# A change to a kernel

A Trainium2 kernel in raw Bass for eight cores. Each change is traced through the code before it is run; then its result is given, and at the end why.

## The inputs

From the reference program:

~~~python
D_MODEL = 1024
BATCH = 8
SEQ = 4096
DEPTH = 1
MEM_LEN = 256
N_MLSTM_HEADS = 4
MLSTM_HEAD_DIM = 128
MLSTM_WIDTH = N_MLSTM_HEADS * MLSTM_HEAD_DIM
CONV_WIDTH = 4
MLSTM_CHUNK = 128
N_DIFF_HEADS = 4
DIFF_QK_DIM = 64
DIFF_V_DIM = 2 * DIFF_QK_DIM
DIFF_WIDTH = N_DIFF_HEADS * DIFF_V_DIM
Q_BLOCK = 128
N_MEM_HEADS = 4
MEM_HEAD_DIM = 128
MEM_WIDTH = N_MEM_HEADS * MEM_HEAD_DIM
MIX_WIDTH = MLSTM_WIDTH + DIFF_WIDTH + MEM_WIDTH
IN_WIDTHS = (MLSTM_WIDTH, MLSTM_WIDTH, MLSTM_WIDTH,
             2 * N_DIFF_HEADS * DIFF_QK_DIM, 2 * N_DIFF_HEADS * DIFF_QK_DIM, DIFF_WIDTH, DIFF_WIDTH,
             MEM_WIDTH, MEM_WIDTH)
IN_WIDTH = 4608
NORM_EPS = 1e-6
def setup_inputs(seed: int = 0) -> dict:
    key = jax.random.key(seed)
    ks = jax.random.split(key, 24)
    nrm = jax.random.normal
    f32 = jnp.float32
    H = N_MLSTM_HEADS
    b_i = 0.1 * nrm(ks[10], (DEPTH, H), f32)
    b_f = 3.0 + 3.0 * jax.random.uniform(ks[11], (DEPTH, H), f32)
    return {
        'x': nrm(ks[0], (BATCH, SEQ, D_MODEL), f32),
        'mem': nrm(ks[1], (BATCH, MEM_LEN, D_MODEL), f32),
        'norm_g': 1.0 + 0.02 * nrm(ks[2], (DEPTH, D_MODEL), f32),
        'w_in': nrm(ks[3], (DEPTH, D_MODEL, IN_WIDTH), f32) * D_MODEL ** -0.5,
        'conv_w': nrm(ks[4], (DEPTH, CONV_WIDTH, MLSTM_WIDTH), f32) * CONV_WIDTH ** -0.5,
        'conv_b': 0.01 * nrm(ks[5], (DEPTH, MLSTM_WIDTH), f32),
        'wq_m': nrm(ks[6], (DEPTH, H, MLSTM_HEAD_DIM, MLSTM_HEAD_DIM), f32) * MLSTM_HEAD_DIM ** -0.5,
        'wk_m': nrm(ks[7], (DEPTH, H, MLSTM_HEAD_DIM, MLSTM_HEAD_DIM), f32) * MLSTM_HEAD_DIM ** -0.5,
        'wv_m': nrm(ks[8], (DEPTH, H, MLSTM_HEAD_DIM, MLSTM_HEAD_DIM), f32) * MLSTM_HEAD_DIM ** -0.5,
        'w_if': nrm(ks[9], (DEPTH, 3 * MLSTM_WIDTH, 2 * H), f32) * (3 * MLSTM_WIDTH) ** -0.5,
        'b_if': jnp.concatenate([b_i, b_f], axis=-1),
        'mnorm_g': 1.0 + 0.02 * nrm(ks[12], (DEPTH, MLSTM_WIDTH), f32),
        'skip_m': 1.0 + 0.02 * nrm(ks[13], (DEPTH, MLSTM_WIDTH), f32),
        'lam_q1': 0.1 * nrm(ks[14], (DEPTH, DIFF_QK_DIM), f32),
        'lam_k1': 0.1 * nrm(ks[15], (DEPTH, DIFF_QK_DIM), f32),
        'lam_q2': 0.1 * nrm(ks[16], (DEPTH, DIFF_QK_DIM), f32),
        'lam_k2': 0.1 * nrm(ks[17], (DEPTH, DIFF_QK_DIM), f32),
        'dnorm_g': 1.0 + 0.02 * nrm(ks[18], (DEPTH, DIFF_WIDTH), f32),
        'mem_norm_g': 1.0 + 0.02 * nrm(ks[19], (DEPTH, D_MODEL), f32),
        'w_mem_kv': nrm(ks[20], (DEPTH, D_MODEL, 2 * MEM_WIDTH), f32) * D_MODEL ** -0.5,
        'w_out': nrm(ks[21], (DEPTH, MIX_WIDTH, D_MODEL), f32) * MIX_WIDTH ** -0.5,
        'final_g': 1.0 + 0.02 * nrm(ks[22], (D_MODEL,), f32),
    }
~~~

## The kernel

This version passes the check below. Parts that the changes do not touch are left out, as marked.

~~~python
import math
from contextlib import ExitStack
import numpy as np
import concourse.bass as bass
import concourse.mybir as mybir
from concourse.bass_utils import run_bass_kernel_spmd
F32 = mybir.dt.float32
BF16 = mybir.dt.bfloat16
AF = mybir.ActivationFunctionType
ALU = mybir.AluOpType
S_LEN = 4096
D = 1024
NT = 32
# ... lines 14 to 18 left out
def build_nc():
    nc = bass.Bass("TRN2", target_bir_lowering=False)
    def din(name, shape):
        return nc.dram_tensor(name, shape, F32, kind="ExternalInput").ap()
# ... lines 23 to 38 left out
    with ExitStack() as top:
        def sbuf(es, name, shape, dt):
            return es.enter_context(nc.sbuf_tensor(name, shape, dt))
        def sem(name):
            return top.enter_context(nc.semaphore(name))
        psw = top.enter_context(nc.psum_tensor("psw", [128, 4096], F32))
        ps = [psw[:, 512 * i:512 * (i + 1)] for i in range(8)]
        cstt = sbuf(top, "cstt", [128, 512], F32)
        ident, triu, m1c, ones_f = (cstt[:, 128 * i:128 * (i + 1)] for i in range(4))
# ... lines 48 to 67 left out
def norm_stage(nc, top, sbuf, sem, ps, cst_d, par_d, wkv_v, win_v, mem_d, x_d, cstt, part,
               mask_bf, ones_bf, ident_bf, kmT, vm1, hT, wm_bf):
    NTILE = 2 + NT
# ... lines 71 to 75 left out
    with ExitStack() as es, nc.Block() as block:
# ... lines 77 to 149 left out
        def _(pe):
            pe.wait_ge(n_const, 1)
            for k in range(NTILE):
                pe.wait_ge(n_xn, k + 1)
                for half in range(2):
                    if k >= 4:
                        pe.wait_ge(n_ev, 2 * (k - 4) + half + 1)
                    psb = ps[2 * (k % 4) + half][:].bitcast(BF16)
                    for j in range(4):
                        c = 4 * half + j
                        t = pe.transpose(out=psb[:, j * 128:(j + 1) * 128], in_=xnb[k % 3][:, c * 128:(c + 1) * 128],
                                         identity=ident_bf[:])
                    t.then_inc(n_tr, 1)
            pe.wait_ge(n_wkv, 128)
            for h in range(4):
                if h < 2:
                    pe.wait_ge(n_ev, 2 * 30 + h + 1)
                else:
                    pe.wait_ge(n_kmev, h - 1)
                for c in range(8):
                    m = pe.matmul(ps[4 + h % 2][:, 0:256], lhsT=wkv_bf[:, c, h * 128:(h + 1) * 128], rhs=memT[:, c, :],
                                  start=c == 0, stop=c == 7, skip_group_check=True)
                m.then_inc(n_km, 1)
            for mt in range(2):
                pe.wait_ge(n_ev, 2 * 31 + mt + 1)
                for c in range(8):
                    m = pe.matmul(ps[6 + mt][:], lhsT=memT[:, c, mt * 128:(mt + 1) * 128], rhs=wkv_bf[:, c, 512:1024],
                                  start=c == 0, stop=c == 7, skip_group_check=True)
                m.then_inc(n_vm, 1)
def mlstm_stage(nc, sbuf, sem, ps, psw, wqkv_d, wif_d, cstt, part, ident_bf, xmy, hT, wm_bf):
    ident, triu, m1c, ones_f = (cstt[:, 128 * i:128 * (i + 1)] for i in range(4))
    NR = 3
    CX = 4
    m_w, m_halo, m_init = sem("m_w"), sem("m_halo"), sem("m_init")
    m_rot = sem("m_rot")
    m_free = [sem("m_free%d" % i) for i in range(NR)]
    m_conv, m_xcv = sem("m_conv"), sem("m_xcv")
    m_wt, m_wtc, m_mg, m_mgc = sem("m_wt"), sem("m_wtc"), sem("m_mg"), sem("m_mgc")
    m_gate, m_gtok = sem("m_gate"), sem("m_gtok")
    g_v, g_a, g_p = sem("g_v"), sem("g_a"), sem("g_p")
    l_s, l_mask, l_ab, l_up = sem("l_s"), sem("l_mask"), sem("l_ab"), sem("l_up")
# ... lines 191 to 207 stand in the diff
    def freed(kind):
        return m_free[use[kind] % NR]
    def nth(kind):
        return use[kind] // NR + 1
    with ExitStack() as es, nc.Block() as block:
        wqkv = sbuf(es, "wqkv", [128, 3, 4, 128], BF16)
        wif_bf = sbuf(es, "wif_bf", [128, 12, 8], BF16)
        mg = sbuf(es, "mg", [128, 2, 4, 8], BF16)
        xcv = sbuf(es, "xcv", [128, 4, S_LEN], BF16)
        gsc = sbuf(es, "gsc", [128, 1536], F32)
        tgb = [gsc[:, 512 * i:512 * (i + 1)].rearrange("p (h d) -> p h d", d=128) for i in range(3)]
        rows = gsc[:, 0:896].rearrange("p (i t) -> p i t", t=128)
        gsp = gsc[:, 896:1152].rearrange("p (i t) -> p i t", t=128)
        Gtok = gsc[:, 1152:1408].rearrange("p (c g) -> p c g", g=8)
        GIr, GFr, LF, Fp, U_, W2_, TH_ = [rows[:, i, :] for i in range(7)]
        colsb = sbuf(es, "colsb", [128, 8], F32)
        rowt = sbuf(es, "rowt", [1, 4, 128], F32)
        Ebc = sbuf(es, "Ebc", [128, 128], F32)
        Wt = sbuf(es, "Wt", [128, 2, 128], F32)
        qTb = [wm_bf[:, 4 * i:4 * i + 4, 0:512] for i in range(2)]
        kTb = [sbuf(es, "kT%d" % i, [128, 4, 512], BF16) for i in range(2)]
        zsb = [sbuf(es, "zs%d" % i, [128, 4, 512], BF16) for i in range(2)]
        wT = kTb[0][:].rearrange("p h t -> p (h t)")[:, 0:1536].rearrange("p (i e) -> p i e", e=128)
        caccb = [zsb[0][:].rearrange("p h t -> p (h t)").bitcast(F32)[:, 512 * i:512 * (i + 1)] for i in range(2)]
        ktb = [sbuf(es, "kt%d" % i, [128, 4, 128], BF16) for i in range(2)]
        V2b = [sbuf(es, "V2_%d" % i, [128, 4, 129], BF16) for i in range(3)]
        sqkb = [sbuf(es, "sqk%d" % i, [128, 4, 128], BF16) for i in range(2)]
        Cn = sbuf(es, "Cn", [128, 4, 129], F32)
        Cnbb = [sbuf(es, "Cnb%d" % i, [128, 4, 129], BF16) for i in range(2)]
        hsb = [sbuf(es, "hs%d" % i, [128, 4, 128], F32) for i in range(3)]
        smb = [sbuf(es, "sm%d" % i, [128, 64], F32) for i in range(2)]
        mhalf = sbuf(es, "mhalf", [128, 4], F32)
        AB = [ps[4], ps[5]]
        UP = [ps[6], ps[7]]
        ABv = psw[:, 2048:3072].rearrange("p (h x) -> p h x", x=256)[:, :, 0:129]
        UPv = psw[:, 3072:4096].rearrange("p (h x) -> p h x", x=256)[:, :, 0:129]
        def col(i):
            return colsb[:, i:i + 1]
        def xcol(t0, n):
            return slice(CX + t0, CX + t0 + n)
        def tok(c):
            return slice(c * 128, (c + 1) * 128)
        def tin(c):
            return slice((c % 4) * 128, (c % 4 + 1) * 128)
        def den_of(c):
            return smb[c % 2][:, 0:4]
        def e2_of(c):
            return smb[c % 2][:, 4:8]
        def mv_of(c):
            return smb[c % 2][:, 48:56].rearrange("p (h t) -> p h t", t=2)
        def rstd_of(c):
            return smb[c % 2][:, 56:60]
        def nmr_of(c):
            return smb[c % 2][:, 60:64]
        @block.gpsimd
        def _(pool):
            for j in range(3):
                pool.dma_start(out=wqkv[:, j, :, :], in_=wqkv_d[j].rearrange("h d e -> d h e")).then_inc(m_w, 16)
            pool.dma_start(out=wif_bf[:], in_=wif_d.rearrange("(j p) g -> p j g", p=128)).then_inc(m_w, 16)
            pool.memset(xmy[:, :, 0:CX], 0.0).then_inc(m_halo, 1)
            pool.memset(mhalf[:], -0.5)
            pool.memset(Cn[:], 0.0)
            pool.memset(Cnbb[0][:], 0.0).then_inc(m_init, 1)
            def skip_x(c):
                pool.wait_ge(m_rot, use[("k", c)] + 1)
                pool.tensor_tensor(out=xcv[:, :, tok(c)], in0=xcv[:, :, tok(c)],
                                   in1=part[:, SK:SK + 4].unsqueeze(2).to_broadcast([128, 4, 128]), op=ALU.mult).then_inc(l_xs, 1)
            def weight_column(c):
                pool.wait_ge(g_v, 16)
                if c >= 3:
                    pool.wait_ge(l_ab, c - 2)
                pool.tensor_copy(out=V2b[c % 3][:, :, 128], in_=Wt[:, 0, 4 * c:4 * c + 4]).then_inc(l_wc, 1)
            def scale(c):
                pool.wait_ge(l_ag, 4 * c + 4)
                pool.wait_ge(l_den, 3 * c + 3)
                if c >= 2:
                    pool.wait_ge(l_ln, 4 * (c - 1))
                pool.tensor_tensor(out=rstd_of(c), in0=mv_of(c)[:, :, 1], in1=e2_of(c), op=ALU.add).then_inc(l_rstd, 1)
                pool.wait_ge(l_rstd, 2 * c + 1)
                pool.tensor_tensor(out=rstd_of(c), in0=rstd_of(c), in1=mhalf[:], op=ALU.pow).then_inc(l_rstd, 1)
# ... lines 288 to 294 stand in the diff
                weight_column(c)
            for c in range(NT):
                skip_x(c)
                if c < NT - 2:
                    weight_column(c + 2)
                if c >= 2:
                    gate_out(c - 2)
                scale(c)
            gate_out(NT - 2)
            gate_out(NT - 1)
        @block.tensor
        def _(pe):
            def take(kind):
                if nth(kind) > 1:
                    pe.wait_ge(freed(kind), nth(kind) - 1)
                return bank(kind)
            def ready(kind):
                pe.wait_ge(freed(kind), nth(kind))
            def project(kind, lhs, rhs):
                o = take(kind)
                for c in range(8):
                    m = pe.matmul(o[:], lhsT=lhs(c), rhs=rhs(c), start=c == 0, stop=c == 7, skip_group_check=True)
                m.then_inc(m_rot, 1)
            def front_block(b, h):
                cols = slice(b * 512, (b + 1) * 512)
                pe.wait_ge(m_xcv, 4 * b + h + 1)
                o = take(("q", 4 * b + h))
                pe.matmul(o[:], lhsT=wqkv[:, 0, h, :], rhs=xcv[:, h, cols], start=True, stop=True,
                          skip_group_check=True).then_inc(m_rot, 1)
# ... lines 324 to 334 stand in the diff
                        src = xcv[:, h, tok(c)] if j == 1 else xmy[:, h, xcol(c * 128, 128)]
                        m = pe.matmul(o[:, h * 128:(h + 1) * 128], lhsT=src, rhs=wqkv[:, j, h, :], start=True, stop=True,
                                      skip_group_check=True)
                    m.then_inc(m_rot, 1)
            def scores(c):
                if c % 4 == 0:
                    for h in range(4):
                        ready(("q", c + h))
# ... lines 343 to 356 stand in the diff
                    oc = slice((h % 2) * 256, (h % 2) * 256 + 129)
                    m = pe.matmul(UP[h // 2][:, oc], lhsT=ktb[c % 2][:, h, :], rhs=V2b[c % 3][:, h, :], start=h % 2 == 0,
# ... lines 359 to 364 stand in the diff
                    pe.wait_ge(l_hs, c)
                    pe.wait_ge(l_den, 3 * (c - 1) + 2)
                else:
                    pe.wait_ge(m_init, 1)
                for h in range(4):
                    oc = slice((h % 2) * 256, (h % 2) * 256 + 129)
                    pe.matmul(AB[h // 2][:, oc], lhsT=sqkb[c % 2][:, h, :], rhs=V2b[c % 3][:, h, :], start=h % 2 == 0,
                              stop=False, skip_group_check=True)
                    m = pe.matmul(AB[h // 2][:, oc], lhsT=qTb[(c // 4) % 2][:, h, tin(c)], rhs=Cnbb[c % 2][:, h, :],
# ... lines 374 to 384 stand in the diff
                t = pe.transpose(out=b[:, (i % 8) * 128:(i % 8 + 1) * 128], in_=wqkv[:, i // 4, i % 4, :], identity=ident_bf[:])
            t.then_inc(m_wt, 1)
            pe.wait_ge(m_wtc, 2)
            for h in range(4):
                pe.matmul(ps[5][:, h * 8:(h + 1) * 8], lhsT=wT[:, h, :], rhs=wif_bf[:, h, :], start=True, stop=False,
                          skip_group_check=True)
                pe.matmul(ps[5][:, h * 8:(h + 1) * 8], lhsT=wT[:, 4 + h, :], rhs=wif_bf[:, 4 + h, :], start=False, stop=True,
                          skip_group_check=True)
            for h in range(4):
                m = pe.matmul(ps[6][:, h * 8:(h + 1) * 8], lhsT=wT[:, 8 + h, :], rhs=wif_bf[:, 8 + h, :], start=True, stop=True,
                              skip_group_check=True)
            m.then_inc(m_mg, 1)
            def gates(b):
                ready(("xm", 4 * b + 3))
                ready(("xm", 4 * b + 2))
                ready(("xm", 4 * b + 1))
                pe.wait_ge(m_xcv, 4 * b + 4)
                if b == 0:
                    pe.wait_ge(m_mgc, 2)
                else:
                    pe.wait_ge(m_gtok, b)
                for tt in range(4):
                    t0 = b * 512 + tt * 128
                    for h in range(4):
                        pe.matmul(ps[3][:, tt * 8:(tt + 1) * 8], lhsT=xcv[:, h, t0:t0 + 128], rhs=mg[:, 0, h, :],
                                  start=h == 0, stop=False, skip_group_check=True)
                        m = pe.matmul(ps[3][:, tt * 8:(tt + 1) * 8], lhsT=xmy[:, h, xcol(t0, 128)], rhs=mg[:, 1, h, :],
                                      start=False, stop=h == 3, skip_group_check=True)
                m.then_inc(m_gate, 1)
            for b in range(NB):
                for h in range(4):
                    project(("xm", 4 * b + h), lambda c: wm_bf[:, c, h * 128:(h + 1) * 128],
                            lambda c: hT[:, c, b * 512:(b + 1) * 512])
                if b >= 1:
                    gates(b - 1)
            gates(NB - 1)
            pe.wait_ge(g_v, 1)
            pe.transpose(out=ps[4][:, 0:128], in_=gsp[:, 0, :], identity=ident)
            pe.transpose(out=ps[4][:, 128:256], in_=gsp[:, 1, :], identity=ident).then_inc(g_p, 1)
            for h in range(4):
                front_block(0, h)
            pe.wait_ge(g_v, 4)
            pe.matmul(ps[4][:, 256:257], lhsT=m1c, rhs=rows[:, 3, 127:128], start=True, stop=True,
                      skip_group_check=True).then_inc(g_p, 1)
            pe.wait_ge(g_v, 8)
            pe.matmul(ps[4][0:1, 384:512], lhsT=rows[:, 4, 127:128], rhs=ident, start=True, stop=True,
                      skip_group_check=True).then_inc(g_p, 1)
            pe.wait_ge(g_v, 13)
            pe.matmul(ps[4][:, 257:258], lhsT=rowt[:, 1, :], rhs=ones_f[0:1, 0:1], start=True, stop=True,
                      skip_group_check=True).then_inc(g_p, 1)
            pe.matmul(ps[5][:, 0:128], lhsT=ones_f[0:1, :], rhs=rowt[:, 3, :], start=True, stop=True,
                      skip_group_check=True).then_inc(g_p, 1)
            pe.wait_ge(g_a, 5)
            for i in range(2):
# ... lines 439 to 457 stand in the diff
            def evac(kind, out, func=AF.Copy, scale=1.0):
                act.wait_ge(m_rot, use[kind] + 1)
                act.activation(out=out, in_=bank(kind)[:], func=func, scale=scale).then_inc(freed(kind), 1)
            def silu_conv(b, h):
                n = 4 * b + h
                act.wait_ge(m_conv, 3 * n + 3)
                act.activation(out=xcv[:, h, b * 512:(b + 1) * 512], in_=caccb[n % 2][:], func=AF.Silu).then_inc(m_xcv, 1)
            act.wait_ge(m_halo, 1)
            for b in range(NB):
                for h in range(4):
                    n = 4 * b + h
                    if n >= 2:
                        silu_conv((n - 2) // 4, (n - 2) % 4)
                    act.wait_ge(m_rot, use[("xm", n)] + 1)
                    act.copy(out=xmy[:, h, xcol(b * 512, 512)], in_=bank(("xm", n))[:])
                    if n >= 2:
                        act.wait_ge(m_xcv, n - 1)
                    act.activation(out=caccb[n % 2][:], in_=bank(("xm", n))[:], func=AF.Identity,
                                   scale=part[:, CONVW + 4 * h + 3:CONVW + 4 * h + 4],
                                   bias=part[:, CONVB + h:CONVB + h + 1]).then_inc(freed(("xm", n)), 1)
            silu_conv(NB - 1, 2)
            silu_conv(NB - 1, 3)
            def front_block(b, h):
                p = b % 2
                if b >= 2 and h == 0:
                    act.wait_ge(l_ab, 4 * (b - 2) + 4)
# ... lines 484 to 499 stand in the diff
            act.wait_ge(g_v, 3)
            act.activation(out=LF, in_=GFr, func=AF.Exp, bias=col(0), scale=-1.0).then_inc(g_a, 1)
            act.wait_ge(g_a, 1)
            act.activation(out=LF, in_=LF, func=AF.Ln, bias=1.0).then_inc(g_a, 1)
            act.wait_ge(g_p, 5)
            act.activation(out=Ebc[:], in_=ps[5][:, 0:128], func=AF.Exp).then_inc(g_a, 1)
            act.wait_ge(g_v, 15)
            act.activation(out=W2_, in_=GIr, func=AF.Exp, bias=col(3)).then_inc(g_a, 1)
            act.activation(out=TH_, in_=Fp, func=AF.Exp, bias=col(4)).then_inc(g_a, 1)
            def carry(c):
                act.wait_ge(l_ct, c)
                if c >= 2:
                    act.wait_ge(l_ab, c - 1)
                act.copy(out=Cnbb[c % 2][:], in_=Cn[:]).then_inc(l_cnb, 1)
            def norm(c):
                act.wait_ge(l_nmr, c + 1)
                for h in range(4):
# ... lines 517 to 532 stand in the diff
            dve.wait_ge(m_wt, 1)
            dve.tensor_copy(out=wT[:, 0:8, :], in_=ps[3][:].bitcast(BF16).rearrange("p (i e) -> p i e", e=128)).then_inc(m_wtc, 1)
            dve.tensor_copy(out=wT[:, 8:12, :],
                            in_=ps[4][:].bitcast(BF16)[:, 0:512].rearrange("p (i e) -> p i e", e=128)).then_inc(m_wtc, 1)
            dve.wait_ge(m_mg, 1)
            dve.tensor_copy(out=mg[:, 0, :, :], in_=ps[5][:, 0:32].rearrange("p (h g) -> p h g", g=8)).then_inc(m_mgc, 1)
            dve.tensor_copy(out=mg[:, 1, :, :], in_=ps[6][:, 0:32].rearrange("p (h g) -> p h g", g=8)).then_inc(m_mgc, 1)
            def gate_rows(b):
                dve.wait_ge(m_gate, b + 1)
                dve.tensor_copy(out=Gtok[:, b * 4:(b + 1) * 4, :],
                                in_=ps[3][:, 0:32].rearrange("p (t g) -> p t g", g=8)).then_inc(m_gtok, 1)
            for b in range(NB):
                for h in range(4):
                    n = 4 * b + h
                    ca = caccb[n % 2]
                    dve.wait_ge(freed(("xm", n)), nth(("xm", n)))
                    for j in range(3):
                        if j >= 1:
                            dve.wait_ge(m_conv, 3 * n + j)
                        dve.scalar_tensor_tensor(out=ca[:], in0=xmy[:, h, xcol(b * 512 + j - 3, 512)],
                                                 scalar=part[:, CONVW + 4 * h + j:CONVW + 4 * h + j + 1], in1=ca[:],
                                                 op0=ALU.mult, op1=ALU.add).then_inc(m_conv, 1)
                if b >= 1:
                    gate_rows(b - 1)
            gate_rows(NB - 1)
            dve.wait_ge(m_gtok, NB)
            dve.tensor_copy(out=gsp[:, 0, :].rearrange("p (c h) -> p c h", h=4), in_=Gtok[:, :, 0:4])
            dve.tensor_copy(out=gsp[:, 1, :].rearrange("p (c h) -> p c h", h=4), in_=Gtok[:, :, 4:8]).then_inc(g_v, 1)
            dve.wait_ge(g_p, 1)
            dve.tensor_copy(out=rows[:, 0:2, :], in_=ps[4][:, 0:256].rearrange("p (a t) -> p a t", t=128)).then_inc(g_v, 1)
            dve.tensor_scalar(out=col(0), in0=part[:, BFC:BFC + 1], scalar1=-1.0, scalar2=None, op0=ALU.mult).then_inc(g_v, 1)
            dve.wait_ge(g_a, 2)
            dve.tensor_tensor_scan(out=Fp, data0=LF, data1=LF, initial=0.0, op0=ALU.add, op1=ALU.bypass).then_inc(g_v, 1)
            dve.wait_ge(g_p, 2)
            dve.tensor_copy(out=col(1), in_=ps[4][:, 256:257]).then_inc(g_v, 1)
            dve.wait_ge(g_v, 5)
            dve.tensor_scalar(out=Fp, in0=Fp, scalar1=col(1), scalar2=None, op0=ALU.add).then_inc(g_v, 1)
            dve.wait_ge(g_v, 6)
            dve.scalar_tensor_tensor(out=GIr, in0=GIr, scalar=part[:, BI:BI + 1], in1=Fp, op0=ALU.add, op1=ALU.add).then_inc(g_v, 1)
            dve.wait_ge(g_v, 7)
            dve.tensor_tensor_scan(out=U_, data0=GIr, data1=GIr, initial=0.0, op0=ALU.max, op1=ALU.bypass).then_inc(g_v, 1)
# ... lines 574 to 595 left out
            def values(c):
                kind = ("v", c)
                dve.wait_ge(m_rot, use[kind] + 1)
                if c >= 3:
                    dve.wait_ge(l_ab, c - 2)
                dve.tensor_tensor(out=V2b[c % 3][:, :, 0:128], in0=bank(kind)[:].rearrange("p (h d) -> p h d", d=128),
                                  in1=Wt[:, 0, 4 * c:4 * c + 4].unsqueeze(2).to_broadcast([128, 4, 128]),
                                  op=ALU.mult).then_inc(freed(kind), 1)
            def mask(c):
                dve.wait_ge(l_s, c + 1)
                if c >= 2:
                    dve.wait_ge(l_ab, c - 1)
                dve.tensor_tensor(out=sqkb[c % 2][:], in0=ps[3][:].rearrange("p (h d) -> p h d", d=128),
                                  in1=triu.unsqueeze(1).to_broadcast([128, 4, 128]), op=ALU.mult).then_inc(l_mask, 1)
            def state(c):
                dve.wait_ge(l_up, c + 1)
                if c >= 1:
                    dve.wait_ge(l_ct, c)
                    dve.wait_ge(l_cnb, c)
                upv = UPv
                dve.tensor_tensor(out=Cn[:], in0=Cn[:], in1=upv, op=ALU.add).then_inc(l_cadd, 1)
                if c + 1 < NT:
                    dve.wait_ge(l_cadd, c + 1)
                    dve.tensor_tensor(out=Cn[:], in0=Cn[:],
                                      in1=Ebc[:, 4 * c + 4:4 * c + 8].unsqueeze(2).to_broadcast([128, 4, 129]),
                                      op=ALU.mult).then_inc(l_ct, 1)
            def finish_stats(c):
                dve.wait_ge(l_rstd, 2 * c + 2)
                dve.scalar_tensor_tensor(out=nmr_of(c), in0=mv_of(c)[:, :, 0], scalar=-1.0, in1=rstd_of(c), op0=ALU.mult,
                                         op1=ALU.mult).then_inc(l_nmr, 1)
            def outputs(c):
                abv = ABv
                sm, hs = smb[c % 2], hsb[c % 3]
                dve.wait_ge(l_ab, c + 1)
                dve.wait_ge(freed(("o", c)), nth(("o", c)))
                if c >= 2:
                    dve.wait_ge(l_ln, 4 * (c - 2) + 4)
                if c >= 3:
                    dve.wait_ge(l_y, c - 2)
                dve.scalar_tensor_tensor(out=den_of(c), in0=abv[:, :, 128], scalar=-1.0, in1=Wt[:, 1, 4 * c:4 * c + 4], op0=ALU.mult,
                                         op1=ALU.max).then_inc(l_den, 1)
                dve.scalar_tensor_tensor(out=hs[:], in0=tgb[c % 3][:], scalar=1.0, in1=abv[:, :, 0:128], op0=ALU.add,
# ... lines 638 to 643 stand in the diff
                dve.wait_ge(l_den, 3 * c + 2)
                dve.scalar_tensor_tensor(out=e2_of(c), in0=den_of(c), scalar=4.0 * EPS, in1=den_of(c), op0=ALU.mult,
                                         op1=ALU.mult).then_inc(l_den, 1)
                dve.wait_ge(l_st, 4 * c + 4)
# ... lines 648 to 677 stand in the diff
    d_init, d_lam, d_lam_a = sem("d_init"), sem("d_lam"), sem("d_lam_a")
    d_rot, d_z = sem("d_rot"), sem("d_z")
    d_rfree = [sem("d_rfree%d" % i) for i in range(8)]
    d_qk, d_exp, d_mask, d_pv, d_oev = sem("d_qk"), sem("d_exp"), sem("d_mask"), sem("d_pv"), sem("d_oev")
    d_c, d_od, d_ss, d_pow, d_on, d_y = (sem("d_" + n) for n in ("c", "od", "ss", "pow", "on", "y"))
    LA, NP, NPRO, NQ = 2, 4, 12, 5
    STEPS = [(h, g, kb) for h in range(NH) for g in range(8) for kb in range(4 * g + 4)]
    NS = len(STEPS)
    START = [i for i, (h, g, kb) in enumerate(STEPS) if kb == 0]
    END = [i for i, (h, g, kb) in enumerate(STEPS) if kb == 4 * g + 3]
    NDIAG = [sum(kb >= 4 * g for h, g, kb in STEPS[:i]) for i in range(NS + 1)]
    JOBS = [(h, b, j) for h in range(NH) for b in range(NB) for j in range(4)]
    JOB_AT = {(9 * (i - NPRO)) // 2: i for i in range(NPRO, len(JOBS))}
    TURN = LA + 7
    TURN_AT = {e + TURN: n for n, e in enumerate(END)}
    LASTIT = NS + TURN + 2
    uses = [("job", i, (7, 0, 1, 2, 3)[i % 5]) for i in range(NPRO)]
    for s in range(LASTIT):
        if s in TURN_AT:
            uses.append(("turn", TURN_AT[s], 7))
        if s in JOB_AT:
            uses.append(("job", JOB_AT[s], 7))
    where = {(kind, i): (u, bank, sum(x[2] == bank for x in uses[:u])) for u, (kind, i, bank) in enumerate(uses)}
    def done(kind, i):
        return where[kind, i][0] + 1
    def bank(kind, i):
        return where[kind, i][1]
    def nth(kind, i):
        return where[kind, i][2] + 1
    def cut(s):
        h, g, kb = STEPS[s]
        return max(0, kb - 4 * g) * 128
    with ExitStack() as es, nc.Block() as block:
        lamt = sbuf(es, "lamt", [128, 8], F32)
        j64 = sbuf(es, "j64", [128, 64], F32)
        wdb = [sbuf(es, "wd%d" % i, [128, 4, 8, 128], BF16) for i in range(2)]
        qdb = [sbuf(es, "qd%d" % i, [128, 512], BF16) for i in range(NQ)]
        kdb = [sbuf(es, "kd%d" % i, [128, S_LEN], BF16) for i in range(2)]
        V1b = [sbuf(es, "V1_%d" % i, [128, 32, 129], BF16) for i in range(2)]
        ptb = [sbuf(es, "pt%d" % i, [128, 2, 512], BF16) for i in range(NP)]
# ... lines 718 to 722 left out
        smb = [sbuf(es, "dsm%d" % i, [128, 20], F32) for i in range(2)]
# ... lines 724 to 728 left out
        def rl1(n):
            return smb[n % 2][:, 0:4]
        def cf(n):
            return smb[n % 2][:, 4:8]
        def e2(n):
            return smb[n % 2][:, 8:12]
        def ss(n):
            return smb[n % 2][:, 12:16]
        def rstd(n):
            return smb[n % 2][:, 16:20]
# ... lines 739 to 757 left out
        def _(pe):
            def take(kind, i):
                if nth(kind, i) > 1:
                    pe.wait_ge(d_rfree[bank(kind, i)], nth(kind, i) - 1)
                return ps[bank(kind, i)]
            def ready(kind, i):
                pe.wait_ge(d_rfree[bank(kind, i)], nth(kind, i))
            def project(i):
# ... lines 766 to 769 left out
                o = take("job", i)
# ... lines 771 to 780 left out
            def scores(s):
                h, g, kb = STEPS[s]
                if s >= 2:
                    pe.wait_ge(d_exp, s - 1)
                else:
                    for b in (2 * s, 2 * s + 1):
                        pe.wait_ge(d_rfree[b], sum(u[2] == b for u in uses))
                if kb == 0:
                    for j in range(2):
                        ready("job", 32 * h + 4 * g + j)
                f = cut(s)
                for m in range(2):
                    r = slice(64 * m, 64 * m + 64)
                    x = pe.matmul(pair(s)[:, m, f:512], lhsT=kdb[h % 2][r, kb * 128:(kb + 1) * 128],
                                  rhs=qdb[(8 * h + g) % NQ][r, f:512], start=True, stop=True, skip_group_check=True)
                x.then_inc(d_qk, 1)
            def values(s):
# ... lines 798 to 803 left out
                if kb == 0:
                    ready("job", 32 * h + 4 * g + 2)
# ... lines 806 to 813 left out
            def turn(n):
                pe.wait_ge(d_on, 4 * n + 4)
                o = take("turn", n)[:].bitcast(BF16)
                for t in range(4):
                    x = pe.transpose(out=o[:, t * 128:(t + 1) * 128], in_=onb[n % 2][:, t, :], identity=ident_bf[:])
# ... lines 819 to 822 left out
            for s in range(LASTIT):
                if s < NS:
                    scores(s)
# ... lines 826 to 832 left out
        def _(act):
            act.wait_ge(d_lam, 2)
            act.activation(out=lamt[:, 2:4], in_=lamt[:, 0:2], func=AF.Exp).then_inc(d_lam_a, 1)
            def gate(i):
                if JOBS[i][2] == 3:
                    act.wait_ge(d_rot, done("job", i))
                    if i >= 4:
                        act.wait_ge(d_rfree[bank("job", i - 4)], nth("job", i - 4))
                    act.activation(out=tz[:], in_=ps[bank("job", i)][:], func=AF.Tanh, scale=0.5).then_inc(d_z, 1)
# ... lines 842 to 852 left out
        def _(dve):
# ... lines 854 to 865 left out
            def evacuate(i):
                h, b, j = JOBS[i]
                o, cols = ps[bank("job", i)], slice(b * 512, (b + 1) * 512)
                free = d_rfree[bank("job", i)]
# ... lines 870 to 930 left out
            def finish(n):
# ... lines 932 to 934 left out
                dve.scalar_tensor_tensor(out=ydT[:, h, cols], in0=ps[bank("turn", n)][:].bitcast(BF16)[:, 0:512],
                                         scalar=dgs[:, h:h + 1], in1=ydT[:, h, cols], op0=ALU.mult,
                                         op1=ALU.mult).then_inc(d_rfree[bank("turn", n)], 1)
# ... lines 938 to 960 left out
def cross_stage(nc, sbuf, sem, ps, psw, win_v, ident_bf, hT, kmT, vm1, ycT):
# ... lines 962 to 966 left out
    with ExitStack() as es, nc.Block() as block:
# ... lines 968 to 992 left out
        def _(pe):
# ... lines 994 to 1009 left out
            def scores(n):
                pe.wait_ge(c_qe, n + 1)
                if n >= 2:
                    pe.wait_ge(c_exp, 4 * (n - 1))
                for t in range(4):
                    m = pe.matmul(sc(n)[:, t, :], lhsT=qcb[n % 2][:, t * 128:(t + 1) * 128], rhs=kmT[:, n // NB, :], start=True,
                                  stop=True, skip_group_check=True)
                m.then_inc(c_s, 1)
            def turn(n):
# ... lines 1019 to 1022 left out
                for t in range(4):
                    for k in range(2):
                        m = pe.transpose(out=o[:, k, t * 128:(t + 1) * 128], in_=pb[n % 2][:, t, k * 128:(k + 1) * 128],
                                         identity=ident_bf[:])
# ... lines 1027 to 1035 left out
            for i in range(NU + 3):
                if 1 <= i <= NU:
                    scores(i - 1)
# ... lines 1039 to 1112 left out
def out_stage(nc, sbuf, sem, ps, wout_v, fg_d, x_d, out_d, hT, ymT, ydT, ycT):
# ... lines 1114 to 1119 left out
    with ExitStack() as es, nc.Block() as block:
# ... lines 1121 to 1134 left out
        def _(sp):
# ... lines 1136 to 1142 left out
            for i in range(NT):
                if i + PF < NT:
# ... lines 1145 to 1147 left out
            for i in range(NT - NXB, NT):
                sp.wait_ge(o_st[i % NXB], 16 * (i // NXB + 1))
        @block.tensor
        def _(pe):
            pe.wait_ge(o_w, 192)
            for i in range(NT):
# ... lines 1154 to 1162 left out
        def _(act):
            for i in range(NT):
# ... lines 1165 to 1173 left out
        def _(dve):
            dve.wait_ge(o_fg, 16)
            for i in range(NT):
# ... lines 1177 to 1236 left out
~~~

## The check

Each version is built for the chip and then run in the instruction-level simulator with its race detector on. The run must end, and the outputs must be finite and agree with the reference within bounds. A version can fail by a data race, a semaphore race, a deadlock, NaN or inf, wrong values, a read of memory that it has not written, or a refusal by the build. The simulator fills memory that was never written with NaN and refuses most reads of bytes that still belong to an earlier tile.

## Change 1, to the kernel above

~~~diff
--- before.py
+++ after.py
@@ -191,17 +191,15 @@
     l_cadd, l_ct, l_cnb, l_wc = sem("l_cadd"), sem("l_ct"), sem("l_cnb"), sem("l_wc")
     l_hs, l_st, l_ag, l_den, l_rstd, l_nmr = (sem("l_" + n) for n in ("hs", "st", "ag", "den", "rstd", "nmr"))
     l_ln, l_xs, l_y = sem("l_ln"), sem("l_xs"), sem("l_y")
+    l_yt, l_bk = sem("l_yt"), sem("l_bk")
     order = [("xm", 4 * b + h) for b in range(NB) for h in range(4)]
     order += [(n, h) for h in range(4) for n in ("q", "kf")]
-    order += [(n, c) for c in range(2) for n in ("z", "o", "k", "v")]
+    order += [(n, c) for c in range(2) for n in ("k", "v", "z", "o")]
     for c in range(NT):
         if c < NT - 4:
             order += [(n, c + 4) for n in ("q", "kf")]
         if c < NT - 2:
-            order += [(n, c + 2) for n in ("z", "o", "k", "v")]
-        if c >= 1:
-            order += [("y", c - 1)]
-    order += [("y", NT - 1)]
+            order += [(n, c + 2) for n in ("k", "v", "z", "o")]
     use = {kind: u for u, kind in enumerate(order)}
     def bank(kind):
         return ps[use[kind] % NR]
@@ -288,7 +286,7 @@
             def gate_out(c):
                 z = ("z", 4 * (c // 4) + 3)
                 pool.wait_ge(freed(z), nth(z))
-                pool.wait_ge(freed(("y", c)), nth(("y", c)))
+                pool.wait_ge(l_bk, c + 1)
                 pool.tensor_tensor(out=xmy[:, :, xcol(c * 128, 128)], in0=hsb[c % 3][:],
                                    in1=zsb[(c // 4) % 2][:, :, tin(c)], op=ALU.mult).then_inc(l_y, 1)
             for c in range(2):
@@ -324,11 +322,13 @@
                 o = take(("kf", 4 * b + h))
                 pe.matmul(o[:], lhsT=wqkv[:, 1, h, :], rhs=xcv[:, h, cols], start=True, stop=True,
                           skip_group_check=True).then_inc(m_rot, 1)
-            def front_chunk(c):
+            def front_gate(c):
                 b, g = c // 4, c % 4
                 project(("z", c), lambda d: wm_bf[:, d, 1024 + g * 128:1024 + (g + 1) * 128],
                         lambda d: hT[:, d, b * 512:(b + 1) * 512])
+            def front_out(c):
                 project(("o", c), lambda d: hT[:, d, tok(c)], lambda d: wm_bf[:, d, 512:1024])
+            def front_kv(c):
                 for n, j in (("k", 1), ("v", 2)):
                     o = take((n, c))
                     for h in range(4):
@@ -343,14 +343,14 @@
                         ready(("kf", c + h))
                 if c >= 1:
                     pe.wait_ge(l_mask, c)
+                if c >= 3:
+                    pe.wait_ge(l_bk, c - 2)
                 for h in range(4):
                     m = pe.matmul(ps[3][:, h * 128:(h + 1) * 128], lhsT=kTb[(c // 4) % 2][:, h, tin(c)],
                                   rhs=qTb[(c // 4) % 2][:, h, tin(c)], start=True, stop=True, skip_group_check=True)
                 m.then_inc(l_s, 1)
             def update(c):
                 ready(("k", c))
-                ready(("v", c))
-                pe.wait_ge(l_wc, c + 1)
                 if c >= 1:
                     pe.wait_ge(l_cadd, c)
                 for h in range(4):
@@ -359,6 +359,8 @@
                                   stop=True, skip_group_check=True)
                 m.then_inc(l_up, 1)
             def attend(c):
+                ready(("v", c))
+                pe.wait_ge(l_wc, c + 1)
                 pe.wait_ge(l_mask, c + 1)
                 if c >= 1:
                     pe.wait_ge(l_cnb, c)
@@ -374,11 +376,13 @@
                                   start=False, stop=True, skip_group_check=True)
                 m.then_inc(l_ab, 1)
             def back(c):
-                o = take(("y", c))
                 pe.wait_ge(l_ln, 4 * c + 4)
+                pe.wait_ge(l_mask, min(c + 3, NT))
+                if c >= 1:
+                    pe.wait_ge(l_bk, c)
                 for h in range(4):
-                    t = pe.transpose(out=o[:, h * 128:(h + 1) * 128], in_=hsb[c % 3][:, h, :], identity=ident)
-                t.then_inc(m_rot, 1)
+                    t = pe.transpose(out=ps[3][:, h * 128:(h + 1) * 128], in_=hsb[c % 3][:, h, :], identity=ident)
+                t.then_inc(l_yt, 1)
             pe.wait_ge(m_w, 64)
             for i in range(12):
                 b = ps[3 + i // 8][:].bitcast(BF16)
@@ -439,19 +443,24 @@
                 t = pe.transpose(out=ps[6][:, 128 * i:128 * (i + 1)], in_=rows[:, 5 + i, :], identity=ident)
             t.then_inc(g_p, 1)
             for c in range(2):
-                front_chunk(c)
+                front_kv(c)
+                front_gate(c)
+                front_out(c)
             scores(0)
             for c in range(NT):
+                attend(c)
                 update(c)
+                if c + 1 < NT:
+                    scores(c + 1)
                 if c < NT - 4:
                     front_block(c // 4 + 1, c % 4)
-                if c + 1 < NT:
-                    scores(c + 1)
                 if c < NT - 2:
-                    front_chunk(c + 2)
-                attend(c)
+                    front_kv(c + 2)
+                    front_gate(c + 2)
                 if c >= 1:
                     back(c - 1)
+                if c < NT - 2:
+                    front_out(c + 2)
             back(NT - 1)
         @block.scalar
         def _(act):
@@ -484,16 +493,17 @@
                     act.wait_ge(l_s, 4 * (b - 2) + 4)
                 evac(("q", 4 * b + h), qTb[p][:, h, :])
                 evac(("kf", 4 * b + h), kTb[p][:, h, :])
-            def front_chunk(c):
+            def front_keys(c):
+                if c >= 2:
+                    act.wait_ge(l_up, c - 1)
+                evac(("k", c), ktb[c % 2][:].rearrange("p h d -> p (h d)"))
+            def front_gates(c):
                 if c >= 8 and c % 4 == 0:
                     act.wait_ge(l_y, c - 4)
                 evac(("z", c), zsb[(c // 4) % 2][:, c % 4, :], AF.Silu)
                 if c >= 3:
                     act.wait_ge(l_hs, c - 2)
                 evac(("o", c), tgb[c % 3][:].rearrange("p h d -> p (h d)"), AF.Tanh, 0.5)
-                if c >= 2:
-                    act.wait_ge(l_up, c - 1)
-                evac(("k", c), ktb[c % 2][:].rearrange("p h d -> p (h d)"))
             act.wait_ge(m_xcv, 4 * NB)
             for h in range(4):
                 front_block(0, h)
@@ -517,16 +527,19 @@
                     act.activation(out=hsb[c % 3][:, h, :], in_=hsb[c % 3][:, h, :], func=AF.Identity,
                                    scale=smb[c % 2][:, 56 + h:57 + h], bias=smb[c % 2][:, 60 + h:61 + h]).then_inc(l_ln, 1)
             for c in range(2):
-                front_chunk(c)
+                front_keys(c)
+                front_gates(c)
             for c in range(NT):
-                if c + 1 < NT:
-                    carry(c + 1)
                 if c < NT - 4:
                     front_block(c // 4 + 1, c % 4)
                 if c < NT - 2:
-                    front_chunk(c + 2)
+                    front_keys(c + 2)
                 if c >= 1:
                     norm(c - 1)
+                if c + 1 < NT:
+                    carry(c + 1)
+                if c < NT - 2:
+                    front_gates(c + 2)
             norm(NT - 1)
         @block.vector
         def _(dve):
@@ -638,6 +651,8 @@
                                          op1=ALU.mult).then_inc(l_hs, 1)
                 dve.wait_ge(l_den, 3 * c + 1)
                 dve.tensor_tensor(out=den_of(c), in0=abv[:, :, 128], in1=den_of(c), op=ALU.max).then_inc(l_den, 1)
+            def moments(c):
+                sm, hs = smb[c % 2], hsb[c % 3]
                 dve.wait_ge(l_hs, c + 1)
                 for h in range(4):
                     dve.bn_stats(out=sm[:, 16 + 8 * h:16 + 8 * h + 6], in_=hs[:, h, :]).then_inc(l_st, 1)
@@ -648,30 +663,29 @@
                 for h in range(4):
                     dve.bn_aggr(out=mv_of(c)[:, h, :], in_=sm[:, 16 + 8 * h:16 + 8 * h + 6]).then_inc(l_ag, 1)
             def back(c):
-                kind = ("y", c)
-                dve.wait_ge(m_rot, use[kind] + 1)
+                dve.wait_ge(l_yt, c + 1)
                 dve.wait_ge(l_xs, c + 1)
                 for h in range(4):
-                    s = dve.scalar_tensor_tensor(out=hsb[c % 3][:, h, :], in0=bank(kind)[:, h * 128:(h + 1) * 128],
+                    s = dve.scalar_tensor_tensor(out=hsb[c % 3][:, h, :], in0=ps[3][:, h * 128:(h + 1) * 128],
                                                  scalar=part[:, MG + h:MG + h + 1], in1=xcv[:, h, tok(c)],
                                                  op0=ALU.mult, op1=ALU.add)
-                s.then_inc(freed(kind), 1)
+                s.then_inc(l_bk, 1)
             for c in range(2):
                 values(c)
             mask(0)
             for c in range(NT):
+                outputs(c)
+                if c >= 1:
+                    finish_stats(c - 1)
                 state(c)
-                if c >= 2:
-                    back(c - 2)
                 if c + 1 < NT:
                     mask(c + 1)
-                if c >= 1:
-                    finish_stats(c - 1)
                 if c < NT - 2:
                     values(c + 2)
-                outputs(c)
+                moments(c)
+                if c >= 1:
+                    back(c - 1)
             finish_stats(NT - 1)
-            back(NT - 2)
             back(NT - 1)
 def diff_stage(nc, sbuf, sem, ps, psw, win_v, part, mask_bf, ident_bf, hT, ydT):
     d_w = [[sem("d_w%d%s" % (i, n)) for n in "kqvz"] for i in range(2)]
~~~

### Trace

1. The diff in order.
   - Setup: adds semaphores `l_yt` and `l_bk`. `order` becomes k, v, z, o per chunk, and "y" leaves the three-bank rotation.
   - Pool `gate_out`: waits on `l_bk` in place of `freed(("y", c))`.
   - PE: `front_chunk` is split into `front_gate`, `front_out` and `front_kv`.
   - PE `scores`: gains a wait on `l_bk`. `update` gives its v and `l_wc` waits to `attend`.
   - PE `back`: writes ps[3], waits on `l_mask` and `l_bk`, increments `l_yt`.
   - PE loop: attend, update, scores(c+1), front_block, front_kv, front_gate, back, front_out.
   - ACT: `front_chunk` is split into `front_keys` and `front_gates`; `carry` moves behind `norm`.
   - DVE: `moments` is split from `outputs`, `back` reads ps[3], and the loop is reordered.

2. Rotation numbers. `use` numbers the kinds in `order`, and each `m_rot` wait needs PE to issue in that order. With NB = 8, xm takes 0..31 and the first q/kf take 32..39. Chunks 0 and 1 then take k40 v41 z42 o43 and k44 v45 z46 o47. Trip c = 0 takes q4=48, kf4=49, k2=50, v2=51, z2=52, o2=53. The PE calls run front_block, front_kv, front_gate, front_out, which is the same order, and `back` no longer increments `m_rot`. The numbering agrees.

3. ps[3] is now shared by scores and the back transposes. Can scores(c+1) overwrite a transpose that DVE still reads? In trip c the latest transpose is back(c-2), and scores(c+1) waits `l_bk` >= c-1, which is DVE back(c-2). At scores(3) the value is 1, and back(0) is the only one issued. In the other direction, back(c-1) waits `l_mask` >= c+2, so mask(c+1) has read scores(c+1). At the end, `min(c + 3, NT)` gives 32 for c = 30 and 31, which mask(31) reaches. back(31) also waits `l_bk` >= 31. These accesses are ordered.

4. V2b has three slots, and attend now precedes update. values(c+2) and weight_column(c+2) wait `l_ab` >= c, which is attend(c-1), yet update(c-1) reads the same slot, column 128 included. Is that read ordered? For DVE, state(c) stands ahead of values(c+2) and waits `l_up` >= c+1. For Pool, scale(c-1) ran in the trip before. It waits `l_ag` >= 4c, produced by moments(c-1), and DVE issues that behind state(c-1), which waits `l_up` >= c. The Trainium skill, on PSUM, gives VectorE and GpSimdE queues as strict FIFO, so DVE passes its `l_up` wait before the moments increment. The slot is closed.

5. AB and UP at the first trip. attend(0) now runs before update(0) and writes ps[4] and ps[5], which the gate stage used. attend(0) waits `l_wc` >= 1, which Pool gives only after `g_v` 16, and PE has already passed `pe.wait_ge(g_a, 5)`, which follows the Ebc read of ps[5]. update(0) stands behind attend(0) on PE and so inherits its v and `l_wc` waits. This closes too.

6. DVE counts. `outputs` adds two to `l_den`, and `moments` adds the third. outputs(c+1) follows moments(c), so 3c+1, 3c+2 and 3c+3 hold. finish_stats(c-1) needs scale(c-1), which needs moments(c-1) of the trip before. No cycle appears there.

7. `scores` has a wait at block starts: `if c % 4 == 0: for h in range(4): ready(("q", c + h))`, with `ready(("kf", c + h))` beside it. Is every named q issued on PE before that wait? Trip c issues front_block(c//4+1, c%4), which is q and kf number 4(c//4)+4+c%4 = c+4. So q4 comes in trip 0, q5 in trip 1, q6 in trip 2 and q7 in trip 3.
   - Trip 0: scores(1) has 1 % 4 = 1, so no such wait.
   - Trips 1 and 2: scores(2) and scores(3), none either.
   - Trip 3: PE runs attend(3), update(3), then scores(4). Here 4 % 4 = 0, so it waits for q4, q5, q6 and q7.

   In the old loop front_block stood above scores(c+1), so q7 had been issued. In the new loop the lines are `update(c)`, `if c + 1 < NT: scores(c + 1)`, then `if c < NT - 4: front_block(c // 4 + 1, c % 4)`. q7 stands behind the wait on the same PE queue.

8. Could the semaphore reach its value another way? Trip 3 starts at use 48 + 18 = 66, so q7 has use 66: bank 0, nth = 66//3 + 1 = 23. The wait is `m_free[0]` >= 23. Earlier uses of bank 0 are 0, 3, ..., 63, which are 22, the last being v4. Each is freed once, so the count stops at 22. The 23rd increment is ACT's `evac(("q", 7), ...)`, which first waits `m_rot` >= 67. PE has issued uses 0..65, so `m_rot` stops at 66. kf7 is stuck likewise: use 67, bank 1, nth 23. PE waits for ACT, and ACT waits for a PE matmul that stands behind PE's wait. The Trainium skill on TensorE limits its reordering to pulling LDWEIGHTS ahead, with matmuls in program order, so no later matmul passes the wait.

9. The other engines then stall. DVE reaches mask(4), which waits `l_s` >= 5, and Pool stops for the next `l_ag`. None of them can raise `m_free[0]`.

10. Forecast. The ps[3] sharing and the V2b slots are ordered by the lines in steps 3 and 4. The cycle in trip 3 is certain on every schedule and is met within the first four chunks, before any output is written. The run should hang with PE inside scores(4).

Verdict before the run: it deadlocks (chance of passing: 2 in 100).

### Result

The version deadlocked.

~~~text
DeadlockException: Deadlock detected!
simulate(): machine quiescent with 5 timeline(s) still parked — deadlock:
  Core 0: PE waits for ACT, ACT waits for PE.
  Core 0: PE is stuck at I-2438 (EventSemaphore): m_free0 (Sem121) is 22 and must be >= 23. ACT I-4592 (Activation, kernel.py:469) would add 1, but comes 1 instruction after I-4591, where ACT is stuck; 52 more instructions would add to it.
  Core 0: ACT is stuck at I-4591 (EventSemaphore, just before kernel.py:469): m_rot (Sem120) is 66 and must be >= 67. PE I-2448 (Matmult, kernel.py:320) would add 1, but comes 10 instructions after I-2438, where PE is stuck; 157 more instructions would add to it.
  Core 0: SP is stuck at I-6687 (EventSemaphore): barrier_Pool_Activation_PE_DVE_SP_release (Sem97) is 0 and must be >= 1. PL I-6690 (EventSemaphore, just before kernel.py:759) would add 4, but comes 401 instructions after I-1119, where PL is stuck; 3 more instructions would add to it.
  Core 0: PL is stuck at I-1119 (EventSemaphore, just before kernel.py:283): l_ag (Sem145) is 12 and must be >= 16. DVE I-5549 (BNStatsAggregate, kernel.py:664) would add 1, but comes 14 instructions after I-5535, where DVE is stuck; 115 more instructions would add to it.
  Core 0: DVE is stuck at I-5535 (EventSemaphore, just before kernel.py:621): l_s (Sem135) is 4 and must be >= 5. PE I-2445 (Matmult, kernel.py:349) would add 1, but comes 7 instructions after I-2438, where PE is stuck; 27 more instructions would add to it.
~~~

## Trying a fix

Steps 7 and 8 found this. PE's stuck `m_free0` wait (22, needs 23) is `ready(("q", 7))` in scores(4); ACT's `m_rot` wait (66, needs 67) is q7's evacuation. front_block must return above scores(c + 1); only that placement is the fault, so the rest stays.

~~~diff
--- before.py
+++ after.py
@@ -451,8 +451,8 @@
                 attend(c)
                 update(c)
+                if c < NT - 4:
+                    front_block(c // 4 + 1, c % 4)
                 if c + 1 < NT:
                     scores(c + 1)
-                if c < NT - 4:
-                    front_block(c // 4 + 1, c % 4)
                 if c < NT - 2:
                     front_kv(c + 2)
~~~

q7 and kf7 are now issued before scores(4) waits, and every later block start repeats this. The `m_rot` order stays q, kf, k, v, z, o. front_block's takes need v(c+1) and z(c+1), released in trip c-1. `skip_x(4)` also stays behind q7's read of `xcv`, through scores(4), mask(4), moments(3) and scale(3). A race that the deadlock hid past trip 3 is the remaining risk, judged small. Chance of passing: 90 in 100.

The patched version passed the check.

The pass shows that issuing q7 and kf7 above `scores(4)` removes the deadlock, and it shows no later fault up to the end; the patched version was not run on a chip. The patch cures the cycle and keeps the rest of the change. It gives up one part, `scores(c + 1)` directly behind `update(c)`, in every trip with a `front_block`, though only trips with c % 4 == 3 need that. No other printed place shows the slip.

## Why change 1 failed

The deciding rule is in the code: a queue that waits on its own later work never passes the wait. Before the change, `front_block` stood above `scores(c + 1)` in the PE loop, so each block's last q and kf were issued ahead of the wait. The Trainium skill on TensorE keeps matmuls in program order, and its hang page names unsatisfiable waits, so a chip would hang too (not run).

The trace in hindsight. Steps 7 and 8 decided it, and both hold against the message, as do the `mask(4)` and `l_ag` stalls of step 9. NB = 8 stands on a left-out line; the message's counts agree with it. The pass of the patched version shows no fault in the ps[3] sharing of step 3, the V2b slots of step 4 or the first trip of step 5, in the simulator only.

To carry over. When calls on one queue are reordered, list what each wait needs, the waits under conditions such as `c % 4 == 0` included, and check on the trip where the condition holds that whatever this queue must issue for the wait, directly or through another engine, is issued before it.
